# A change to a kernel

A Trainium2 kernel in raw Bass. Each change is traced through the code before it is run; then its result is given, and at the end why.

## The inputs

From the reference program:

~~~python
D_MODEL = 1024
BATCH = 1
SEQ = 512
DEPTH = 1
CHUNK = 128
A_HEADS = 4
A_HEAD_DIM = 128
A_WIDTH = A_HEADS * A_HEAD_DIM
POOL_WINDOWS = (2, 4, 8, 16)
B_GROUP_DIM = 128
B_WIDTH = len(POOL_WINDOWS) * B_GROUP_DIM
C_WIDTH = 512
CONV_WIDTH = 3
N_BRANCH = 3
IN_SPLIT_SIZES = (A_WIDTH, A_WIDTH, B_WIDTH, C_WIDTH, C_WIDTH, C_WIDTH, N_BRANCH * D_MODEL)
IN_COLS = sum(IN_SPLIT_SIZES)
_FF_RAW = -(-8 * D_MODEL // 3)
D_FF = -(-_FF_RAW // 256) * 256
N_MOD = 6
EPS = 1e-6
kernel_name = "hybrid_gmlp_pool_conv_gated_trunk"
_drawn_inputs = setup_inputs
def setup_inputs(seed: int = 0) -> dict:
    key = jax.random.key(seed)
    ks = jax.random.split(key, 24)
    f32 = jnp.float32
    nrm = lambda k, shape, scale: (jax.random.normal(k, shape, f32) * scale).astype(f32)
    L, D = DEPTH, D_MODEL
    return {
        "x": nrm(ks[0], (BATCH, SEQ, D), 1.0),
        "c": nrm(ks[1], (BATCH, D), 1.0),
        "w_mod": nrm(ks[2], (L, D, N_MOD * D), 0.5 * D ** -0.5),
        "b_mod": nrm(ks[3], (L, N_MOD * D), 0.02),
        "g_mix": 1.0 + nrm(ks[4], (L, D), 0.05),
        "w_in": nrm(ks[5], (L, D, IN_COLS), D ** -0.5),
        "gm_ln_g": 1.0 + nrm(ks[6], (L, A_WIDTH), 0.05),
        "gm_ln_b": nrm(ks[7], (L, A_WIDTH), 0.02),
        "gm_w_s": nrm(ks[8], (L, A_HEADS, CHUNK, CHUNK), CHUNK ** -0.5),
        "gm_b_s": 1.0 + nrm(ks[9], (L, A_HEADS, CHUNK), 0.05),
        "w_pa": nrm(ks[10], (L, A_WIDTH, D), A_WIDTH ** -0.5),
        "pool_w": nrm(ks[11], (L, len(POOL_WINDOWS), B_GROUP_DIM, B_GROUP_DIM), B_GROUP_DIM ** -0.5),
        "pool_scale": 1.0 + nrm(ks[12], (L, B_WIDTH), 0.1),
        "w_pb": nrm(ks[13], (L, B_WIDTH, D), B_WIDTH ** -0.5),
        "conv_w": nrm(ks[14], (L, CONV_WIDTH, C_WIDTH), CONV_WIDTH ** -0.5),
        "w_pc": nrm(ks[15], (L, C_WIDTH, D), C_WIDTH ** -0.5),
        "w_o": nrm(ks[16], (L, D, D), D ** -0.5),
        "g_ffn": 1.0 + nrm(ks[17], (L, D), 0.05),
        "w_13": nrm(ks[18], (L, D, 2 * D_FF), D ** -0.5),
        "w_2": nrm(ks[19], (L, D_FF, D), D_FF ** -0.5),
        "g_final": 1.0 + nrm(ks[20], (D,), 0.05),
    }
def setup_inputs(seed=0):
    import zlib
    import numpy as np
    out = dict(_drawn_inputs(seed))
    spreads = {}
    factors = {'gm_ln_g': 8.0, 'gm_ln_b': 42.775, 'gm_b_s': 8.0, 'pool_scale': 3.924, 'g_ffn': 4.259}
    for name, (base, spread) in spreads.items():
        noise = np.random.default_rng([zlib.crc32(name.encode()), seed]).standard_normal(out[name].shape)
        drawn = base * np.exp(spread * noise) if base else spread * noise
        out[name] = __import__('jax').numpy.asarray(drawn.astype(out[name].dtype))
    for name, factor in factors.items():
        out[name] = (out[name] * factor).astype(out[name].dtype)
    return out
~~~

## The kernel

This version passes the check below. Parts that the changes do not touch are left out, as marked.

~~~python
import concourse.bass as bass
from concourse import mybir
from contextlib import ExitStack
fp32 = mybir.dt.float32
fp32r = mybir.dt.float32r
ALU = mybir.AluOpType
ACT = mybir.ActivationFunctionType
P = 128
D = 1024
SEQ = 512
TT = SEQ // P
KD = D // P
HEADS = 4
WIDTH = 512
KW = WIDTH // P
WINDOWS = (2, 4, 8, 16)
DFF = 2816
KF = DFF // P
EPS = 1e-6
RING = 4
SLOT = 1024
BIG = 3 * KW * P
PAD = 16
# ... lines 24 to 28 left out
N_C = N_CONV + 12
N_WO = N_C + 4 * KD
N_UP = N_WO + KD
N_DOWN = N_UP + 2 * KF
N_END = N_DOWN + KF
AHEAD = 2
V_C, V_GMIX, V_GFFN, V_PSC, V_CONV, V_LNG, V_LNB, V_END = 0, 8, 16, 24, 28, 40, 44, 48
YA, YB, YC, MERGED = 0, 4, 8, 12
# ... lines 37 to 39 left out
def build(nc, x, c, w_mod, b_mod, g_mix, w_in, gm_ln_g, gm_ln_b, gm_w_s, gm_b_s, w_pa, pool_w,
          pool_scale, w_pb, conv_w, w_pc, w_o, g_ffn, w_13, w_2, g_final, out):
    ctx = ExitStack()
    with ctx:
        def sb(name, shape, dt=fp32):
            return ctx.enter_context(nc.sbuf_tensor(name, shape, dt))
        def sem(name):
            return ctx.enter_context(nc.semaphore(name))
        x_tok = sb("x_tok", [P, TT, D])
# ... lines 49 to 51 left out
        h_hi = sb("h_hi", [P, KD, SEQ], fp32r)
        h_lo = sb("h_lo", [P, KD, SEQ], fp32r)
# ... lines 54 to 58 left out
        pads = sb("pads", [P, 3, PAD + SEQ])
        tmp = sb("tmp", [P, D])
        ident = sb("ident", [P, P])
        ones = sb("ones", [P, P])
        rows = sb("rows", [P, P])
        vec = sb("vec", [P, V_END])
        c_act = sb("c_act", [P, KD])
        a1 = sb("a1", [P, KD])
        b1 = sb("b1", [P, KD])
        cols2 = sb("cols2", [P, 2, KD])
        a2 = sb("a2", [P, KD])
# ... lines 70 to 75 stand in the diff
        mv = sb("mv", [P, TT, 2])
        fix = sb("fix", [P, PAD])
        ws_raw = mod_w[:, 0:512]
# ... lines 79 to 86 left out
        h2_tmp = mod_w[:, 0:1024]
        gfin_row = mod_w[:, 1024:2048]
        x1n = [mod_w[:, 1024:2048], pads[:, :, :].rearrange("p a b -> p (a b)")[:, 0:D]]
# ... lines 90 to 95 left out
        ps = [ctx.enter_context(nc.psum_tensor(f"bank{i}", [P, 512], fp32)) for i in range(8)]
        s_x = [sem(f"x_landed{t}") for t in range(TT)]
        s_vec = sem("vectors_landed")
        s_cl = sem("c_landed")
        s_small = sem("branch_weights_landed")
# ... lines 101 to 106 stand in the diff
        s_whi = sem("slab_hi_ready")
        s_wlo = sem("slab_lo_ready")
        s_used = sem("slab_used")
        s_vect = sem("vectors_transposed")
        s_vecsb = sem("vectors_in_sbuf")
        s_c = sem("c_act_ready")
        s_ssq = sem("squares_summed")
        s_ms = sem("mean_squares_ready")
        s_rstd = sem("rstd_ready")
# ... lines 116 to 124 left out
        s_hhi = sem("h_hi_ready")
        s_hlo = sem("h_lo_ready")
# ... lines 127 to 136 left out
        s_first = sem("first_stage_tile_ready")
# ... lines 138 to 152 left out
        s_y = sem("branch_products_read")
        s_m = sem("merged_ready")
        s_mhi = sem("merged_hi_ready")
        s_mlo = sem("merged_lo_ready")
        s_wo = sem("mixed_ready")
        s_x1 = sem("x1_ready")
        s_x1n = sem("x1_normed")
        s_x1t = sem("x1_transposed")
        s_h2a = sem("h2_read_act")
        s_h2d = sem("h2_read_dve")
        s_h2hi = sem("h2_hi_ready")
        s_h2lo = sem("h2_lo_ready")
        s_a = sem("silu_ready")
        s_g = sem("hidden_ready")
        s_ghi = sem("hidden_hi_ready")
        s_glo = sem("hidden_lo_ready")
# ... lines 169 to 175 stand in the diff
        b_mod_m = b_mod.rearrange("o (m n) -> o m n", m=6)
        w_13_k = w_13.rearrange("(k p) n -> p k n", p=P)
        w_p_k = [w.rearrange("(k p) n -> p k n", p=P) for w in (w_pa, w_pb, w_pc)]
        def raw(n, width=SLOT):
            return raw_w[:, slot_at(n):slot_at(n) + width]
        def hi(n, width=SLOT):
            return w_hi[:, slot_at(n):slot_at(n) + width]
        def lo(n, width=SLOT):
# ... lines 184 to 189 stand in the diff
            def early(*values):
                for v in values:
                    sp.compute_val(v)
            def load(n, dst, src, it=None, step=RING):
                if n >= RING:
                    sp.wait_ge(s_wlo, n - 3 if it is None else it * step + (n - 3))
                return sp.dma_start(dst, src)
            def load_cols(n, w_k, col, it=None, step=RING):
                if it is not None:
                    early(col * 4, it * step + (n - 3))
                load(n, raw(n).rearrange("p (k n) -> p k n", k=KD), w_k[:, :, bass.ds(col, P)],
# ... lines 201 to 227 stand in the diff
            load_cols(N_XB + 1, w_in_k, COL_XB + P)
            sp.wait_ge(s_acc, KD)
            sp.dma_start(ws_raw.rearrange("p (h s) -> p h s", h=HEADS),
                         gm_w_s.rearrange("h t s -> t h s")).then_inc(s_small, 16)
            sp.dma_start(pool_sb.rearrange("p (g d) -> p g d", g=4),
# ... lines 233 to 253 left out
            with sp.Fori(1, KD) as j:
                load_cols(N_C, w_in_k, j * P + COL_GATE, j)
                col = j * P - P
# ... lines 257 to 278 left out
            sp.wait_ge(s_mlo, KD)
            sp.wait_ge(s_mhi, KD)
            for t in range(TT):
                sp.dma_start(x_tok[:, t, :], x[t * P:(t + 1) * P, :]).then_inc(s_x[t], 16)
# ... lines 283 to 288 left out
            sp.wait_ge(s_x1t, 2 * TT)
            sp.dma_start(gfin_row, g_final.rearrange("(o n) -> o n", o=1).broadcast_to((P, D))).then_inc(s_gfin, 16)
            for k in range(KF):
# ... lines 292 to 298 stand in the diff
        @block.gpsimd
        def _(pool):
            nc.gpsimd.memset(mod_b[:, :, :], 0.0).then_inc(s_zero, 1)
            nc.gpsimd.memset(ident[:, :], 0.0).then_inc(s_zero, 1)
            pool.wait_ge(s_zero, 2)
            nc.gpsimd.affine_select(out=ident[:, :], in_=ident[:, :], compare_op=ALU.not_equal, fill=1.0,
                                    base=0, pattern=[[-1, P]], channel_multiplier=1).then_inc(s_const, 1)
# ... lines 306 to 308 left out
            for i in range(PAD):
                last = nc.gpsimd.memset(recip[:, i:i + 1], 1.0 / (i + 1))
            last.then_inc(s_const, 1)
            pool.wait_ge(s_const, 2)
            steps = 0
            def inverse_root(i, t, width, source, scale):
                nonlocal steps
                nc.gpsimd.tensor_scalar(ms[:, i, t:t + width], source, scale, EPS, ALU.mult, ALU.add)\
                    .then_inc(s_ms, 1)
                steps += 1
                pool.wait_ge(s_ms, steps)
                return nc.gpsimd.tensor_tensor(rstd[:, i, t:t + width], ms[:, i, t:t + width],
                                               half[:, t:t + width], ALU.pow)
# ... lines 322 to 328 stand in the diff
                                        ALU.subtract).then_inc(s_wlo, 1)
            pool.wait_ge(s_small, 48)
            nc.gpsimd.affine_select(out=ws_raw.rearrange("p (h s) -> p h s", h=HEADS),
                                    in_=ws_raw.rearrange("p (h s) -> p h s", h=HEADS),
                                    compare_op=ALU.is_ge, fill=0.0, base=0,
# ... lines 334 to 343 stand in the diff
                big = n >= N_C + 3 and n <= N_WO - 1 and (n - N_C) % 4 == 3
                s = n % RING
                before = 16 * (n // RING + 1)
                each = 16
                if s == 0:
                    first = (N_C + 3) // RING
                    extra = min(max(n // RING + 1 - first, 0), KD) * 32
                    before += extra
                    if it is not None and big:
                        each = 48
                act.wait_ge(s_raw[s], before if it is None else it * each + before)
                if n >= RING:
# ... lines 356 to 368 stand in the diff
                if t >= 1:
                    act.wait_ge(s_ssq, t)
                nc.scalar.activation(tmp[:, :], x_tok[:, t, :], ACT.Square,
                                     accum_out=ssq[:, i, t:t + 1]).then_inc(s_ssq, 1)
            def x_copy(t):
                act.wait_ge(s_xt, 2 * t + 1)
                nc.scalar.activation(x_tok[:, t, 0:512], ps[2 * (t % 3)][:, :], ACT.Copy).then_inc(s_xta, 1)
# ... lines 376 to 384 stand in the diff
                act.wait_ge(s_ab, k + 1)
                act.wait_ge(s_xtd, TT)
                act.wait_ge(s_xta, TT)
                if k >= 2:
                    act.wait_ge(s_hlo, k - 1)
                buf = tmp[:, (k % 2) * 512:(k % 2 + 1) * 512]
                nc.scalar.activation(buf.rearrange("p (t s) -> p t s", t=TT), x_tok[:, :, k * P:(k + 1) * P],
                                     ACT.Identity, bias=b1[:, k:k + 1], scale=a1[:, k:k + 1]).then_inc(s_h, 1)
                act.wait_ge(s_h, k + 1)
                nc.scalar.activation(h_hi[:, k, :], buf, ACT.Copy).then_inc(s_hhi, 1)
# ... lines 395 to 417 left out
            def yb_hi(g):
                act.wait_ge(s_pm, g + 1)
                nc.scalar.activation(act_hi[:, YB + g, :], ps[7][:, :], ACT.Copy,
                                     scale=vec[:, V_PSC + g:V_PSC + g + 1]).then_inc(s_ybhi, 1)
# ... lines 422 to 445 left out
            with act.Fori(0, KD) as j:
# ... lines 447 to 456 left out
                nc.scalar.activation(act_hi[:, bass.ds(j + MERGED, 1), :], merge[0], ACT.Copy).then_inc(s_mhi, 1)
                gate_copy(1, 1, j)
            for n in range(N_WO + AHEAD, N_UP):
                split_hi(n)
            def square1(t):
                act.wait_ge(s_x1, t + 1)
                if t >= 2:
# ... lines 464 to 469 stand in the diff
                    act.wait_ge(s_h2lo, t)
                for k in range(4):
                    last = nc.scalar.activation(h2_tmp[:, k * P:(k + 1) * P], ps[2 * t][:, k * P:(k + 1) * P],
                                                ACT.Identity, bias=cols2[:, 0, k:k + 1], scale=a2[:, k:k + 1])
                last.then_inc(s_h2a, 1)
            def h2_high(t):
                act.wait_ge(s_h2a, t + 1)
                act.wait_ge(s_h2d, t + 1)
                nc.scalar.activation(h_hi[:, :, t * P:(t + 1) * P], h2_tmp.rearrange("p (k s) -> p k s", k=KD),
                                     ACT.Copy).then_inc(s_h2hi, 1)
            square1(0)
            h2_part(0)
            square1(1)
# ... lines 483 to 493 stand in the diff
            split_hi(N_UP + 3)
            h2_high(3)
            def silu(f, it=None):
                act.wait_ge(s_used, N_UP + 2 * f + 1 if it is None else it * 4 + (N_UP + 2 * f + 1))
                if it is not None:
                    act.wait_ge(s_g, it * 2 + (f - 1))
                nc.scalar.activation(pads[:, f, 0:512], ps[2 * f][:, :], ACT.Silu).then_inc(s_a, 1)
            def hidden_hi(f, it=None):
                act.wait_ge(s_g, f + 1 if it is None else it * 2 + (f + 1))
                at = f if it is None else bass.ds(it * 2 + f, 1)
                nc.scalar.activation(act_hi[:, at, :], tmp[:, f * 512:(f + 1) * 512], ACT.Copy).then_inc(s_ghi, 1)
# ... lines 505 to 510 left out
            with act.Fori(1, KF // 2) as i:
                for f in range(2):
                    n = N_UP + 2 * f
                    split_hi(n + AHEAD, it=i)
                    silu(f, i)
                    split_hi(n + 1 + AHEAD, it=i)
# ... lines 517 to 528 stand in the diff
            def link(ins, meanwhile=None):
                part["steps"] += 1
                ins.then_inc(s_dve, 1)
                if meanwhile:
                    meanwhile()
                n = part["first"] + part["steps"]
                dve.wait_ge(s_dve, n if part["it"] is None else part["it"] * part["each"] + n)
            def split_lo(n, it=None, step=RING, width=SLOT):
                dve.wait_ge(s_whi, n + 1 if it is None else it * step + (n + 1))
                nc.vector.tensor_tensor(lo(n, width), raw(n, width), hi(n, width).bitcast(fp32),
                                        ALU.subtract).then_inc(s_wlo, 1)
            dve.wait_ge(s_vect, 1)
            nc.vector.tensor_copy(vec[:, 0:KD], ps[6][:, 0:KD]).then_inc(s_vecsb, 1)
            def x_copy(t):
                dve.wait_ge(s_xt, 2 * t + 2)
                nc.vector.tensor_copy(x_tok[:, t, 512:1024], ps[2 * (t % 3) + 1][:, :]).then_inc(s_xtd, 1)
            def x_norm(t):
# ... lines 546 to 563 stand in the diff
                nc.vector.tensor_copy(b1[:, k:k + 1], ps[7][:, 0:1])
# ... lines 565 to 590 stand in the diff
            for t in range(TT):
                dve.wait_ge(s_vg, t + 1)
                link(nc.vector.bn_stats(stats[:, t, :], v_tok[t]))
                nc.vector.bn_aggr(mv[:, t, :], stats[:, t, :]).then_inc(s_mv, 1)
            def v_norm():
                dve.wait_ge(s_lnr, 1)
                for t in range(TT):
                    nc.vector.tensor_scalar(v_tok[t], v_tok[t], mv[:, t, 0:1], rstd[:, 1, t:t + 1],
                                            ALU.subtract, ALU.mult).then_inc(s_vn, 1)
            def pool(g):
                win = WINDOWS[g]
                dve.wait_ge(s_xb, g + 1)
                src = 0
                for lev in range(g + 1):
                    lag = 1 << lev
                    dst = 1 + lev % 2
                    link(nc.vector.tensor_tensor(pads[:, dst, PAD:PAD + SEQ], pads[:, src, PAD:PAD + SEQ],
                                                 pads[:, src, PAD - lag:PAD + SEQ - lag], ALU.add))
                    src = dst
# ... lines 610 to 622 left out
            def bias_rows():
                dve.wait_ge(s_rs, 1)
                for h in range(HEADS):
                    last = nc.vector.scalar_tensor_tensor(
# ... lines 627 to 681 left out
            with dve.Fori(0, KD) as j:
# ... lines 683 to 692 left out
                for b in range(3):
# ... lines 694 to 701 left out
                    if b == 2:
                        nc.vector.tensor_tensor(merge[0], merge[0], merge[1], ALU.add).then_inc(s_m, 1)
                dve.wait_ge(s_mhi, j + 1)
                nc.vector.tensor_tensor(act_lo[:, bass.ds(j + MERGED, 1), :], merge[0],
                                        act_hi[:, bass.ds(j + MERGED, 1), :].bitcast(fp32),
                                        ALU.subtract).then_inc(s_mlo, 1)
                dve.wait_ge(s_red, j * 2 + (KD + 2))
                nc.vector.tensor_copy(cols2[:, 1, bass.ds(j, 1)], ps[3][:, 0:1]).then_inc(s_ab, 1)
            assert part["steps"] == links
            part.update(it=None, first=part["first"] + KD * links, steps=0)
            dve.wait_ge(s_ab, 3 * KD)
            link(nc.vector.scalar_tensor_tensor(out=a2[:, :], in0=cols2[:, 1, :], scalar=1.0,
                                                in1=vec[:, V_GFFN:V_GFFN + KD], op0=ALU.add, op1=ALU.mult))
# ... lines 715 to 731 stand in the diff
                dve.wait_ge(s_x[t], 32)
                residual(t, s_wo, N_UP, gate_row[0], s_x1)
            def x1_norm(t):
                dve.wait_ge(s_rstd, TT + t + 1)
                nc.vector.tensor_scalar(x1n[t % 2], x_tok[:, t, :], rstd[:, 2, t:t + 1], None, ALU.mult)\
                    .then_inc(s_x1n, 1)
            def h2_part(t):
                dve.wait_ge(s_x1t, 2 * t + 2)
                if t >= 1:
                    dve.wait_ge(s_h2lo, t)
                for k in range(4, KD):
                    last = nc.vector.tensor_scalar(h2_tmp[:, k * P:(k + 1) * P],
                                                   ps[2 * t + 1][:, (k - 4) * P:(k - 3) * P],
                                                   a2[:, k:k + 1], cols2[:, 0, k:k + 1], ALU.mult, ALU.add)
# ... lines 746 to 770 stand in the diff
            h2_low(3)
            def hidden(f, it=None):
                dve.wait_ge(s_used, N_UP + 2 * f + 2 if it is None else it * 4 + (N_UP + 2 * f + 2))
                dve.wait_ge(s_a, f + 1 if it is None else it * 2 + (f + 1))
                nc.vector.tensor_tensor(tmp[:, f * 512:(f + 1) * 512], ps[2 * f + 1][:, :], pads[:, f, 0:512],
                                        ALU.mult).then_inc(s_g, 1)
            def hidden_low(f, it=None):
                dve.wait_ge(s_ghi, f + 1 if it is None else it * 2 + (f + 1))
                at = slice(f, f + 1) if it is None else bass.ds(it * 2 + f, 1)
                nc.vector.tensor_tensor(act_lo[:, at, :], tmp[:, f * 512:(f + 1) * 512],
                                        act_hi[:, at, :].bitcast(fp32), ALU.subtract).then_inc(s_glo, 1)
# ... lines 782 to 797 left out
            def out_tile(t):
                dve.wait_ge(s_rstd, 2 * TT + t + 1)
                for q in range(2):
                    part_x = x_tok[:, t, q * 512:(q + 1) * 512]
                    nc.vector.scalar_tensor_tensor(out=part_x, in0=part_x, scalar=rstd[:, 3, t:t + 1],
                                                   in1=gfin_row[:, q * 512:(q + 1) * 512],
                                                   op0=ALU.mult, op1=ALU.mult).then_inc(s_o, 1)
            for t in range(TT):
# ... lines 806 to 812 stand in the diff
                nc.tensor.matmul(dst, w[0], m[0], start=start, stop=False)
                nc.tensor.matmul(dst, w[1], m[0], start=False, stop=False)
                return nc.tensor.matmul(dst, w[0], m[1], start=False, stop=stop)
            def weights(n, a, width=P):
                return hi(n, BIG if n % RING == 0 else SLOT)[:, a:a + width], \
                    lo(n, BIG if n % RING == 0 else SLOT)[:, a:a + width]
            def slab_ready(n, it=None, step=RING):
                pe.wait_ge(s_whi, n + 1 if it is None else it * step + (n + 1))
                pe.wait_ge(s_wlo, n + 1 if it is None else it * step + (n + 1))
            def hT(k, a=0, b=SEQ):
                return h_hi[:, k, a:b], h_lo[:, k, a:b]
            def acts(k, a=0, b=SEQ):
                return act_hi[:, k, a:b], act_lo[:, k, a:b]
            def project(n, bank, it=None, a=0, b=SEQ, used=True):
                slab_ready(n, it)
                for k in range(KD):
                    last = three(ps[bank][:, a:b], weights(n, k * P), hT(k, a, b), k == 0, k == KD - 1)
                if used:
                    last.then_inc(s_used, 1)
# ... lines 832 to 834 left out
            def row(dst, bias, m):
                return nc.tensor.matmul(dst, ones[:, :], mod_acc[:, bias, m * P:(m + 1) * P],
                                        start=True, stop=True)
            def reduce1(k):
                pe.wait_ge(s_acc, k + 1)
                if k >= 1:
                    pe.wait_ge(s_ab, k)
                column(ps[7][:, 0:1], k % 2, 0)
                column(ps[7][:, 1:2], k % 2, 1).then_inc(s_red, 1)
# ... lines 844 to 855 stand in the diff
                    pe.wait_ge(s_xtd, 1)
                for q in range(2):
                    for i in range(4):
                        k = 4 * q + i
                        last = nc.tensor.transpose(ps[2 * (t % 3) + q][:, i * P:(i + 1) * P],
                                                   x_tok[:, t, k * P:(k + 1) * P], ident[:, :])
                    last.then_inc(s_xt, 1)
            pe.wait_ge(s_vecsb, 2)
# ... lines 864 to 866 left out
            def product(k, i):
                if i < TT:
                    return (h_hi[:, k, i * P:(i + 1) * P], h_lo[:, k, i * P:(i + 1) * P]), \
                        weights(k, V0, 512)
                return weights(k, (i - 4) * P), hT(k)
            for k in range(KD):
                pe.wait_ge(s_whi, k + 1)
                pe.wait_ge(s_hhi, k + 1)
                if k < KD - 1:
# ... lines 876 to 885 left out
                    pe.wait_ge(s_hlo, k + 1)
                    for i in range(7):
                        w, m = product(k, i)
                        last = nc.tensor.matmul(ps[i][:, :], w[0] if i >= TT else w[1],
# ... lines 890 to 899 stand in the diff
                for h in range(HEADS):
                    last = nc.tensor.transpose(ps[6][:, h * P:(h + 1) * P], ws_raw[:, h * P:(h + 1) * P],
                                               ident[:, :])
                last.then_inc(s_wst, 1)
# ... lines 904 to 914 left out
            def gate_tokens(h):
# ... lines 916 to 920 left out
                for t in range(TT):
                    last = nc.tensor.matmul(ps[6][:, t * P:(t + 1) * P], v_tok[t][:, h * P:(h + 1) * P],
# ... lines 923 to 946 left out
            with pe.Fori(0, KD) as j:
# ... lines 948 to 957 left out
                for b, first in enumerate((YA, YB, YC)):
                    for k in range(KW):
                        last = three(ps[5 + b][:, :], weights(N_C + 3, (b * KW + k) * P), acts(first + k),
                                     k == 0, k == KW - 1)
                    last.then_inc(s_yp if b < 2 else s_used, 1)
# ... lines 963 to 966 left out
                row(ps[4][:, 0:P], 1, 1).then_inc(s_red, 1)
            def token_product(n, k, t, first, last):
                for q in range(2):
# ... lines 970 to 986 stand in the diff
                last.then_inc(s_used, 1)
            def x1_transpose(t):
                pe.wait_ge(s_x1n, t + 1)
                for q in range(2):
                    for i in range(4):
                        k = 4 * q + i
                        last = nc.tensor.transpose(ps[2 * t + q][:, i * P:(i + 1) * P],
# ... lines 994 to 1008 stand in the diff
                pe.wait_ge(s_h2a, 2)
                pe.wait_ge(s_h2lo, 2)
                for i in range(2):
                    project(N_UP + 2 * m + i, 2 * m + i, a=0, b=2 * P, used=False)
                if m == 0:
                    x1_transpose(TT - 1)
            pe.wait_ge(s_h2lo, TT)
# ... lines 1016 to 1023 left out
            for k in range(KF - 4):
                slab_ready(N_DOWN + k)
                for t in (2, 3, 0, 1):
                    if k == 0 and t == 0:
                        pe.wait_ge(s_a, KF)
                        pe.wait_ge(s_g, KF)
# ... lines 1030 to 1045 stand in the diff
            "w_13", "w_2"}
def kernel(**inputs):
    import numpy as np
# ... lines 1049 to 1062 left out
~~~

## The check

Each version is built for the chip and then run in the instruction-level simulator with its race detector on. The run must end, and the outputs must be finite and agree with the reference within bounds. A version can fail by a data race, a semaphore race, a deadlock, NaN or inf, wrong values, a read of memory that it has not written, or a refusal by the build. The simulator fills memory that was never written with NaN and refuses most reads of bytes that still belong to an earlier tile.

## Change 1, to the kernel above

~~~diff
--- before.py
+++ after.py
@@ -70,6 +70,7 @@
         recip = sb("recip", [P, PAD])
         half = sb("half", [P, TT])
         ssq = sb("ssq", [P, 3, TT])
+        ssq_last = sb("ssq_last", [P, 6])
         ms = sb("ms", [P, 4, TT])
         rstd = sb("rstd", [P, 4, TT])
         stats = sb("stats", [P, TT, 6])
@@ -101,6 +102,7 @@
         s_gfin = sem("gfinal_landed")
         s_raw = [sem(f"raw_landed{i}") for i in range(RING)]
         s_mod = [sem(f"mod_landed{i}") for i in range(2)]
+        s_mod2 = [sem(f"mod_second_half_landed{i}") for i in range(2)]
         s_out = sem("out_stored")
         s_const = sem("constants_ready")
         s_zero = sem("zeros_ready")
@@ -169,7 +171,9 @@
         s_yp = sem("branch_projected")
         s_dn = sem("ffn_out_ready")
         s_x2 = sem("x2_ready")
+        s_xg = sem("x2_times_g_ready")
         s_o = sem("out_ready")
+        s_ol = sem("last_half_ready")
         s_dve = sem("vector_step")
         w_in_k = w_in.rearrange("(k p) n -> p k n", p=P)
         w_mod_k = w_mod.rearrange("(k p) (m n) -> p k m n", p=P, m=6)
@@ -184,6 +188,9 @@
             return w_lo[:, slot_at(n):slot_at(n) + width]
         def mod_slot(i):
             return mod_w[:, i * 2048:(i + 1) * 2048].rearrange("p (k m n) -> p k m n", k=KD, m=2)
+        def tile_low(engine, t):
+            engine.tensor_tensor(h_lo[:, :, t * P:(t + 1) * P], h2_tmp.rearrange("p (k s) -> p k s", k=KD),
+                                 h_hi[:, :, t * P:(t + 1) * P].bitcast(fp32), ALU.subtract).then_inc(s_h2lo, 1)
         block = ctx.enter_context(nc.Block())
         @block.sync
         def _(sp):
@@ -201,27 +208,35 @@
                      it, step).then_inc(s_raw[n % RING], 16)
             def load_rows(n, w, k):
                 load(n, raw(n), w[k * P:(k + 1) * P, :]).then_inc(s_raw[n % RING], 16)
-            def load_mod_w(buf, i, which, col):
+            def load_mod_w(buf, i, which, col, k0=0, k1=KD):
                 for m in range(2):
-                    sp.dma_start(mod_slot(buf)[:, :, m, :], w_mod_k[:, :, which + m, bass.ds(col, P)])\
-                        .then_inc(s_mod[i], 16)
+                    sp.dma_start(mod_slot(buf)[:, k0:k1, m, :], w_mod_k[:, k0:k1, which + m, bass.ds(col, P)])\
+                        .then_inc((s_mod2 if k0 else s_mod)[i], 16)
             def load_mod_b(i, which, col):
                 sp.dma_start(mod_b[0:1, i, :].rearrange("o (m n) -> o m n", m=2),
                                     b_mod_m[:, which:which + 2, bass.ds(col, P)]).then_inc(s_mod[i], 16)
             def load_first(k):
                 load(k, raw(k)[:, 0:896], w_in[k * P:(k + 1) * P, 128:1024]).then_inc(s_raw[k % RING], 16)
-            load_mod_w(0, 0, 0, 0)
+            load_mod_w(0, 0, 0, 0, 0, KD // 2)
+            load_mod_w(0, 0, 0, 0, KD // 2)
             sp.dma_start(x_tok[:, 0, :], x[0:P, :]).then_inc(s_x[0], 16)
             sp.wait_ge(s_zero, 1)
             load_mod_b(0, 0, 0)
             for t in range(1, TT):
                 sp.dma_start(x_tok[:, t, :], x[t * P:(t + 1) * P, :]).then_inc(s_x[t], 16)
+            for dst, src in ((V_GMIX, g_mix), (V_GFFN, g_ffn), (V_PSC, pool_scale), (V_CONV, conv_w),
+                             (V_LNG, gm_ln_g), (V_LNB, gm_ln_b)):
+                src = src.rearrange("o (k p) -> (o k) p", p=P)
+                sp.dma_start(rows[dst - KD:dst - KD + src.shape[0], :], src).then_inc(s_vec, 16)
             load_first(0)
             for k in range(1, KD):
                 if k >= 2:
+                    sp.wait_ge(s_dve, (KD - 1) * (k - 2) + KD // 2)
+                load_mod_w(k % 2, k % 2, 0, k * P, 0, KD // 2)
+                load_mod_b(k % 2, 0, k * P)
+                if k >= 2:
                     sp.wait_ge(s_acc, k - 1)
-                load_mod_w(k % 2, k % 2, 0, k * P)
-                load_mod_b(k % 2, 0, k * P)
+                load_mod_w(k % 2, k % 2, 0, k * P, KD // 2)
                 load_first(k)
             load_cols(N_U0, w_in_k, COL_U)
             load_cols(N_XB, w_in_k, COL_XB)
@@ -292,7 +307,10 @@
                 load_rows(N_DOWN + k, w_2, k)
             for t in range(TT):
                 for q in range(2):
-                    sp.wait_ge(s_o, 2 * t + q + 1)
+                    if t < TT - 1 or q == 0:
+                        sp.wait_ge(s_o, 2 * t + q + 1)
+                    else:
+                        sp.wait_ge(s_ol, 1)
                     sp.dma_start(out[t * P:(t + 1) * P, q * 512:(q + 1) * 512],
                                  x_tok[:, t, q * 512:(q + 1) * 512]).then_inc(s_out, 16)
             sp.wait_ge(s_out, 16 * 2 * TT)
@@ -322,7 +340,13 @@
             for t in range(TT):
                 pool.wait_ge(s_ssq, t + 1)
                 inverse_root(0, t, 1, ssq[:, 0, t:t + 1], 1.0 / D).then_inc(s_rstd, 1)
+            def h_low(k):
+                pool.wait_ge(s_hhi, k + 1)
+                nc.gpsimd.tensor_tensor(h_lo[:, k, :], tmp[:, (k % 2) * 512:(k % 2 + 1) * 512],
+                                        h_hi[:, k, :].bitcast(fp32), ALU.subtract).then_inc(s_hlo, 1)
             for n in range(N_U0 + 1):
+                if n >= 1:
+                    h_low(n - 1)
                 width = 896 if n < N_U0 else SLOT
                 pool.wait_ge(s_whi, n + 1)
                 nc.gpsimd.tensor_tensor(lo(n, width), raw(n, width), hi(n, width).bitcast(fp32),
@@ -334,10 +358,29 @@
                                     pattern=[[0, HEADS], [-1, P]], channel_multiplier=1).then_inc(s_mask, 1)
             pool.wait_ge(s_mv, TT)
             inverse_root(1, 0, TT, mv[:, :, 1], 1.0).then_inc(s_lnr, 1)
-            for i, base in ((1, TT), (2, 2 * TT)):
-                for t in range(TT):
+            def last_root(i, first):
+                nonlocal steps
+                t = TT - 1
+                pool.wait_ge(s_ssq, first)
+                nc.gpsimd.tensor_scalar(ssq[:, i, t:t + 1], ssq_last[:, 2 * i:2 * i + 1], 1.0 / D, EPS,
+                                        ALU.mult, ALU.add).then_inc(s_ms, 1)
+                steps += 1
+                pool.wait_ge(s_ms, steps)
+                pool.wait_ge(s_ssq, first + 1)
+                nc.gpsimd.tensor_scalar(ms[:, i + 1, t:t + 1], ssq_last[:, 2 * i + 1:2 * i + 2], 1.0 / D,
+                                        ssq[:, i, t:t + 1], ALU.mult, ALU.add).then_inc(s_ms, 1)
+                steps += 1
+                pool.wait_ge(s_ms, steps)
+                nc.gpsimd.tensor_tensor(rstd[:, i + 1, t:t + 1], ms[:, i + 1, t:t + 1], half[:, t:t + 1],
+                                        ALU.pow).then_inc(s_rstd, 1)
+            for i, base in ((1, TT), (2, 2 * TT + 1)):
+                for t in range(TT - 1):
                     pool.wait_ge(s_ssq, base + t + 1)
                     inverse_root(i + 1, t, 1, ssq[:, i, t:t + 1], 1.0 / D).then_inc(s_rstd, 1)
+                    if i == 1 and t >= 1:
+                        pool.wait_ge(s_h2hi, t)
+                        tile_low(nc.gpsimd, t - 1)
+                last_root(i, base + TT)
         @block.scalar
         def _(act):
             def split_hi(n, it=None, step=RING, width=SLOT):
@@ -356,13 +399,6 @@
                     act.wait_ge(s_used, n - 3 if it is None else it * step + (n - 3))
                 nc.scalar.activation(hi(n, width), raw(n, width), ACT.Copy).then_inc(s_whi, 1)
             act.dma_start(c_rows, c.rearrange("o (k p) -> (o k) p", p=P)).then_inc(s_cl, 16)
-            for dst, src in ((V_GMIX, g_mix.rearrange("o (k p) -> (o k) p", p=P)),
-                             (V_GFFN, g_ffn.rearrange("o (k p) -> (o k) p", p=P)),
-                             (V_PSC, pool_scale.rearrange("o (k p) -> (o k) p", p=P)),
-                             (V_CONV, conv_w.rearrange("w (k p) -> (w k) p", p=P)),
-                             (V_LNG, gm_ln_g.rearrange("o (k p) -> (o k) p", p=P)),
-                             (V_LNB, gm_ln_b.rearrange("o (k p) -> (o k) p", p=P))):
-                act.dma_start(rows[dst - KD:dst - KD + src.shape[0], :], src).then_inc(s_vec, 16)
             act.wait_ge(s_vecsb, 1)
             nc.scalar.activation(c_act[:, :], vec[:, V_C:V_C + KD], ACT.Silu).then_inc(s_c, 1)
             def square(t, i):
@@ -376,9 +412,8 @@
             for t in range(TT):
                 act.wait_ge(s_x[t], 16)
                 square(t, 0)
-                if t >= 2:
-                    x_copy(t - 2)
-            x_copy(2)
+            for t in range(3):
+                x_copy(t)
             split_hi(0, width=896)
             x_copy(3)
             def h_block(k):
@@ -464,6 +499,11 @@
                     act.wait_ge(s_x1t, 2 * (t - 1))
                 nc.scalar.activation(x1n[t % 2], x_tok[:, t, :], ACT.Square,
                                      accum_out=ssq[:, 1, t:t + 1]).then_inc(s_ssq, 1)
+            def square1_last(q):
+                act.wait_ge(s_x1, TT + q)
+                act.wait_ge(s_x1t, 2 * (TT - 2))
+                nc.scalar.activation(x1n[1][:, q * 512:(q + 1) * 512], x_tok[:, TT - 1, q * 512:(q + 1) * 512],
+                                     ACT.Square, accum_out=ssq_last[:, 2 + q:3 + q]).then_inc(s_ssq, 1)
             def h2_part(t):
                 act.wait_ge(s_x1t, 2 * t + 1)
                 if t >= 1:
@@ -483,11 +523,12 @@
             h2_high(0)
             h2_part(1)
             square1(2)
+            h2_high(1)
             split_hi(N_UP)
-            h2_high(1)
+            square1_last(0)
             split_hi(N_UP + 1)
-            square1(3)
             h2_part(2)
+            square1_last(1)
             h2_high(2)
             split_hi(N_UP + 2)
             h2_part(3)
@@ -517,12 +558,21 @@
                     hidden_hi(f, i)
             for n in range(N_DOWN + AHEAD, N_END):
                 split_hi(n)
-            for t in range(TT):
+            for t in range(TT - 1):
                 act.wait_ge(s_x2, t + 1)
                 if t >= 1:
-                    act.wait_ge(s_ssq, 2 * TT + t)
+                    act.wait_ge(s_ssq, 2 * TT + 1 + t)
                 nc.scalar.activation(pads[:, 0:2, 0:512], x_tok[:, t, :].rearrange("p (a b) -> p a b", a=2),
                                      ACT.Square, accum_out=ssq[:, 2, t:t + 1]).then_inc(s_ssq, 1)
+            act.wait_ge(s_ssq, 3 * TT)
+            for q in range(2):
+                act.wait_ge(s_x2, TT + q)
+                nc.scalar.activation(pads[:, q, 0:512], x_tok[:, TT - 1, q * 512:(q + 1) * 512],
+                                     ACT.Square, accum_out=ssq_last[:, 4 + q:5 + q]).then_inc(s_ssq, 1)
+            act.wait_ge(s_xg, 2)
+            act.wait_ge(s_rstd, 3 * TT)
+            nc.scalar.activation(x_tok[:, TT - 1, 512:D], tmp[:, 512:D], ACT.Copy,
+                                 scale=rstd[:, 3, TT - 1:TT]).then_inc(s_ol, 1)
         @block.vector
         def _(dve):
             part = {"first": 0, "each": 0, "it": None, "steps": 0}
@@ -546,18 +596,20 @@
                 dve.wait_ge(s_rstd, t + 1)
                 nc.vector.tensor_scalar(x_tok[:, t, :], x_tok[:, t, :], rstd[:, 0, t:t + 1], None, ALU.mult)\
                     .then_inc(s_xn, 1)
-            def mod_pair(v, buf, i, it=None, landed=None, meanwhile=None):
+            def mod_pair(v, buf, i, it=None, landed=None, landed2=None, meanwhile=None):
                 dve.wait_ge(s_mod[i], landed)
                 if it is not None or v >= 2:
                     dve.wait_ge(s_red, v - 1 if it is None else it * 2 + (v - 1))
                 acc = mod_acc[:, i, :]
                 piece = mod_w[:, buf * 2048:(buf + 1) * 2048].rearrange("p (k n) -> p k n", k=KD)
                 for k in range(KD):
+                    if k == KD // 2 and landed2 is not None:
+                        dve.wait_ge(s_mod2[i], landed2)
                     ins = nc.vector.scalar_tensor_tensor(out=acc, in0=piece[:, k, :], scalar=c_act[:, k:k + 1],
                                                          in1=acc if k else mod_b[:, i, :],
                                                          op0=ALU.mult, op1=ALU.add)
                     if k < KD - 1:
-                        link(ins, meanwhile if k == KD // 2 else None)
+                        link(ins, (meanwhile or {}).get(k))
                 ins.then_inc(s_acc, 1)
             def columns1(k):
                 dve.wait_ge(s_red, k + 1)
@@ -565,26 +617,21 @@
                 nc.vector.scalar_tensor_tensor(out=a1[:, k:k + 1], in0=ps[7][:, 1:2], scalar=1.0,
                                                in1=vec[:, V_GMIX + k:V_GMIX + k + 1],
                                                op0=ALU.add, op1=ALU.mult).then_inc(s_ab, 1)
-            def h_low(k):
-                dve.wait_ge(s_hhi, k + 1)
-                nc.vector.tensor_tensor(h_lo[:, k, :], tmp[:, (k % 2) * 512:(k % 2 + 1) * 512],
-                                        h_hi[:, k, :].bitcast(fp32), ALU.subtract).then_inc(s_hlo, 1)
             dve.wait_ge(s_c, 1)
-            mod_pair(0, 0, 0, landed=48)
+            mod_pair(0, 0, 0, landed=48, landed2=32, meanwhile={3: lambda: x_norm(0), 5: lambda: x_norm(1)})
+            x_norm(2)
+            x_copy(0)
             dve.wait_ge(s_vect, 2)
             nc.vector.tensor_copy(vec[:, KD:V_END], ps[6][:, KD:V_END]).then_inc(s_vecsb, 1)
-            x_norm(0)
+            x_norm(3)
             dve.wait_ge(s_vecsb, 2)
             columns1(0)
             for t in range(1, TT):
-                x_norm(t)
-                x_copy(t - 1)
-            x_copy(TT - 1)
-            for k in range(KD - 1):
-                v = k + 1
-                mod_pair(v, v % 2, v % 2, landed=48 * (v // 2 + 1), meanwhile=lambda: h_low(k))
-                columns1(v)
-            h_low(KD - 1)
+                x_copy(t)
+            for v in range(1, KD):
+                mod_pair(v, v % 2, v % 2, landed=48 * (v // 2 + 1), landed2=32 * (v // 2 + 1),
+                         meanwhile={2: lambda: columns1(v - 1)} if v >= 2 else None)
+            columns1(KD - 1)
             dve.wait_ge(s_wlo, N_U0 + 1)
             split_lo(N_U0 + 1)
             split_lo(N_U0 + 2)
@@ -715,17 +762,21 @@
             for n in range(N_WO + AHEAD, N_UP):
                 split_lo(n)
             def residual(t, done, used, row, ready):
-                if t < TT - 1:
-                    dve.wait_ge(done, t + 1)
-                else:
-                    dve.wait_ge(s_used, used)
+                dve.wait_ge(done, t + 1)
                 if t >= 1:
                     dve.wait_ge(ready, t)
                 for q in range(2):
-                    ins = nc.vector.tensor_tensor(tmp[:, q * 512:(q + 1) * 512], ps[2 * t + q][:, :],
-                                                  row[:, q * 512:(q + 1) * 512], ALU.mult)
-                link(ins)
-                nc.vector.tensor_tensor(x_tok[:, t, :], x_tok[:, t, :], tmp[:, :], ALU.add).then_inc(ready, 1)
+                    cols = slice(q * 512, (q + 1) * 512)
+                    if t == TT - 1 and q == 1:
+                        dve.wait_ge(s_used, used)
+                    ins = nc.vector.tensor_tensor(tmp[:, cols], ps[2 * t + q][:, :], row[:, cols], ALU.mult)
+                    if t == TT - 1:
+                        link(ins)
+                        nc.vector.tensor_tensor(x_tok[:, t, cols], x_tok[:, t, cols], tmp[:, cols], ALU.add)\
+                            .then_inc(ready, 1)
+                if t < TT - 1:
+                    link(ins)
+                    nc.vector.tensor_tensor(x_tok[:, t, :], x_tok[:, t, :], tmp[:, :], ALU.add).then_inc(ready, 1)
             def x1_tile(t):
                 if t == 0:
                     dve.wait_ge(s_row, 2 * KD)
@@ -746,25 +797,22 @@
                 last.then_inc(s_h2d, 1)
             def h2_low(t):
                 dve.wait_ge(s_h2hi, t + 1)
-                nc.vector.tensor_tensor(h_lo[:, :, t * P:(t + 1) * P], h2_tmp.rearrange("p (k s) -> p k s", k=KD),
-                                        h_hi[:, :, t * P:(t + 1) * P].bitcast(fp32), ALU.subtract)\
-                    .then_inc(s_h2lo, 1)
+                tile_low(nc.vector, t)
             x1_tile(0)
             x1_norm(0)
             x1_tile(1)
             h2_part(0)
             x1_norm(1)
-            h2_low(0)
             x1_tile(2)
             h2_part(1)
+            x1_norm(2)
             split_lo(N_UP)
-            x1_norm(2)
-            h2_low(1)
             x1_tile(3)
+            h2_part(2)
             split_lo(N_UP + 1)
-            h2_part(2)
+            dve.wait_ge(s_h2lo, 2)
+            h2_low(2)
             x1_norm(3)
-            h2_low(2)
             split_lo(N_UP + 2)
             h2_part(3)
             split_lo(N_UP + 3)
@@ -806,7 +854,15 @@
                 residual(t, s_dn, N_END, gate_row[1], s_x2)
                 if t >= 1:
                     out_tile(t - 1)
-            out_tile(TT - 1)
+            dve.wait_ge(s_x2, TT + 1)
+            for q in range(2):
+                cols = slice(q * 512, (q + 1) * 512)
+                nc.vector.tensor_tensor(tmp[:, cols], x_tok[:, TT - 1, cols], gfin_row[:, cols], ALU.mult)\
+                    .then_inc(s_xg, 1)
+            dve.wait_ge(s_xg, 1)
+            dve.wait_ge(s_rstd, 3 * TT)
+            nc.vector.tensor_scalar(x_tok[:, TT - 1, 0:512], tmp[:, 0:512], rstd[:, 3, TT - 1:TT], None, ALU.mult)\
+                .then_inc(s_o, 1)
         @block.tensor
         def _(pe):
             def three(dst, w, m, start, stop):
@@ -844,12 +900,13 @@
             pe.wait_ge(s_const, 2)
             pe.wait_ge(s_cl, 16)
             nc.tensor.transpose(ps[6][:, 0:KD], c_rows, ident[0:KD, 0:KD]).then_inc(s_vect, 1)
-            pe.wait_ge(s_vec, 6 * 16)
-            pe.wait_ge(s_vecsb, 1)
-            nc.tensor.transpose(ps[6][:, KD:V_END], rows[0:V_END - KD, :],
-                                ident[0:V_END - KD, 0:V_END - KD]).then_inc(s_vect, 1)
-            reduce1(0)
             for t in range(TT):
+                if t == 2:
+                    pe.wait_ge(s_vec, 6 * 16)
+                    pe.wait_ge(s_vecsb, 1)
+                    nc.tensor.transpose(ps[6][:, KD:V_END], rows[0:V_END - KD, :],
+                                        ident[0:V_END - KD, 0:V_END - KD]).then_inc(s_vect, 1)
+                    reduce1(0)
                 pe.wait_ge(s_xn, t + 1)
                 if t == 3:
                     pe.wait_ge(s_xta, 1)
@@ -890,10 +947,16 @@
                                                 m[1] if i >= TT else m[0], start=False, stop=False)
                     last.then_inc(s_used, 1)
                 else:
+                    for i in range(7):
+                        w, m = product(k, i)
+                        nc.tensor.matmul(ps[i][:, :], w[0], m[0], start=False, stop=False)
                     pe.wait_ge(s_wlo, k + 1)
                     pe.wait_ge(s_hlo, k + 1)
                     for i in range(7):
-                        three(ps[i][:, :], *product(k, i), False, True).then_inc(s_first if i < 6 else s_used, 1)
+                        w, m = product(k, i)
+                        nc.tensor.matmul(ps[i][:, :], w[1], m[0], start=False, stop=False)
+                        nc.tensor.matmul(ps[i][:, :], w[0], m[1], start=False, stop=True)\
+                            .then_inc(s_first if i < 6 else s_used, 1)
             def ws_transpose():
                 pe.wait_ge(s_mask, 1)
                 pe.wait_ge(s_ug, 3)
@@ -970,17 +1033,26 @@
                     ins = three(ps[2 * t + q][:, :], acts(k, t * P, (t + 1) * P), weights(n, q * 512, 512),
                                 first, last)
                 return ins
+            def last_tile(n, kk, first, done):
+                t = TT - 1
+                for q in range(2):
+                    for k in range(kk - 4, kk):
+                        last = three(ps[2 * t + q][:, :], acts(first + k, t * P, SEQ),
+                                     weights(n + k, q * 512, 512), False, k == kk - 1)
+                        if q == 1:
+                            last.then_inc(s_used, 1)
+                    if q == 0:
+                        last.then_inc(done, 1)
             for k in range(4):
                 slab_ready(N_WO + k)
                 pe.wait_ge(s_mlo, k + 1)
-                for t in range(TT):
+                for t in (0, 3, 2, 1):
                     if k == 0 and t == 0:
                         pe.wait_ge(s_sig, 3 * KD)
                     if k == 0 and t == 1:
                         pe.wait_ge(s_ab, 3 * KD)
+                    if k == 0 and t == 2:
                         pe.wait_ge(s_row, 2 * KD)
-                    if k == 0 and t == 2:
-                        pe.wait_ge(s_y, 3 * KD - 2)
                     if k == 0 and t == 3:
                         pe.wait_ge(s_y, 3 * KD)
                     last = token_product(N_WO + k, MERGED + k, t, k == 0, False)
@@ -994,15 +1066,15 @@
                                                    x1n[t % 2][:, k * P:(k + 1) * P], ident[:, :])
                     last.then_inc(s_x1t, 1)
             for t in range(TT):
-                for k in range(4, KD):
-                    if t == 0:
-                        slab_ready(N_WO + k)
-                        pe.wait_ge(s_mlo, k + 1)
-                    last = token_product(N_WO + k, MERGED + k, t, False, k == KD - 1)
-                    if t == TT - 1:
-                        last.then_inc(s_used, 1)
                 if t < TT - 1:
+                    for k in range(4, KD):
+                        if t == 0:
+                            slab_ready(N_WO + k)
+                            pe.wait_ge(s_mlo, k + 1)
+                        last = token_product(N_WO + k, MERGED + k, t, False, k == KD - 1)
                     last.then_inc(s_wo, 1)
+                else:
+                    last_tile(N_WO, KD, MERGED, s_wo)
                 if t >= 1:
                     x1_transpose(t - 1)
             for m in range(2):
@@ -1030,16 +1102,14 @@
                     pe.wait_ge(s_glo, k + 1)
                     last = token_product(N_DOWN + k, k, t, k == 0, False)
                 last.then_inc(s_used, 1)
-            for t in range(TT):
+            for t in range(TT - 1):
                 for k in range(KF - 4, KF):
                     if t == 0:
                         slab_ready(N_DOWN + k)
                         pe.wait_ge(s_glo, k + 1)
                     last = token_product(N_DOWN + k, k, t, False, k == KF - 1)
-                    if t == TT - 1:
-                        last.then_inc(s_used, 1)
-                if t < TT - 1:
-                    last.then_inc(s_dn, 1)
+                last.then_inc(s_dn, 1)
+            last_tile(N_DOWN, KF, 0, s_dn)
 _INS = ["x", "c", "w_mod", "b_mod", "g_mix", "w_in", "gm_ln_g", "gm_ln_b", "gm_w_s", "gm_b_s", "w_pa",
         "pool_w", "pool_scale", "w_pb", "conv_w", "w_pc", "w_o", "g_ffn", "w_13", "w_2", "g_final"]
 _SQUEEZE = {"x", "w_mod", "w_in", "gm_w_s", "gm_b_s", "w_pa", "pool_w", "w_pb", "conv_w", "w_pc", "w_o",
~~~

### Trace

1. Hunks in order.
- `ssq_last` [P,6] and semaphores `s_mod2[0..1]`, `s_xg`, `s_ol` are new. `tile_low` writes `h_lo` from `h2_tmp` and `h_hi`.
- SP: `w_mod` slabs load in two halves, the small vectors move here from ACT, and the last output half waits on `s_ol`.
- Pool: `h_low(k)`, `last_root` and `tile_low` for tiles 0 and 1 are added.
- ACT: x copies come after the squares. The last tile squares in halves. A final scaled copy is new.
- DVE: `mod_pair` takes `landed2` and a dict. x norms and `columns1` move, `residual(3)` is split, and the final multiply precedes the scale.
- PE: the vector transpose moves to t == 2, the k == 7 branch is split, token order is (0,3,2,1), and `last_tile` is new.

2. Can the early half reload overwrite bytes still being read? For pair k, SP waits `(KD - 1) * (k - 2) + KD // 2`: 4 at k=2, 18 at k=4, 39 at k=7. A pair makes 7 links, and the other printed first-phase items (`x_norm`, `x_copy`, `columns1`) make none. Count 7(k-2)+4 is therefore completion of instruction 3 of pair k-2. Pieces 0..3 and `mod_b[:, i, :]`, read at instruction 0, are free. The second half waits `s_acc` k-1, the end of that pair.

3. Are the landing counts exact? `s_mod[i]` gets 2*16+16 = 48 per use, and `s_mod2[i]` gets 32. For v=0 the waits are 48 and 32; for v=5, 144 and 96; for v=7, 192 and 128. The next first half on the same semaphore is issued after instruction 3 of the older pair, which has already passed its `s_mod` wait. The next second half follows the older pair's `s_acc`. Two DMA uses never fill one count together, which is the hazard that the Trainium skill's DMA page describes. Later calls use k0=0 and k1=KD, so all goes to `s_mod`, and its starting count is unchanged.

4. Startup order. DVE runs pair 0 with `x_norm(0)` and `x_norm(1)` inside it, then `x_norm(2)`, `x_copy(0)`, the wait on `s_vect` 2, `x_norm(3)`, `columns1(0)`. PE transposes tiles 0 and 1 on `s_xn` 1 and 2. At t=2 it waits `s_vec` 96 and `s_vecsb` 1, writes bank 6, and `reduce1(0)` needs `s_acc` 1, which precedes `x_norm(2)`. Tile 3 reuses banks 0 and 1 after `s_xta` 1 and `s_xtd` 1. ACT reaches `x_copy(0)` after four squares, none of which waits on PE. No cycle appears. The vector rows total 8+8+4+12+4+4 = 40 = V_END-KD, and the `conv_w` pattern is only renamed.

5. `columns1(v - 1)` inside pair v: can it close a cycle? It waits `s_red` v, from `reduce1(v-1)`, which needs `s_acc` v and `s_ab` v-1. The last comes from `columns1(v-2)` in pair v-1, or for v=2 from the earlier `columns1(0)`. At v=7 it handles column 6, and column 7 follows the loop. The place of `reduce1(k+1)` in PE's loop is among the left out lines. If it follows `s_hhi` k+1, that needs `s_ab` k+1 from pair k+1, whose `columns1(k)` waits on `reduce1(k)`, one PE iteration earlier.

6. `h_low` on Pool. Before lo(n) Pool needs `s_hhi` n. ACT's `h_block(k)` needs `s_hlo` k-1. SP's `load_first(7)` needs `s_wlo` 4, thus lo(3), `h_low(2)`, `h_block(2)` and `s_ab` 3 in pair 3, already loaded. Assuming N_U0 = 8 (its line is left out, but it follows from eight `load_first` slabs), `h_low` 0..7 all occur. Does a later `tmp` writer outrun Pool? DVE waits `s_wlo` N_U0+1, issued on Pool after `h_low(7)`. PE waits `s_hlo` 8 before `s_first`. The next ACT user of `tmp` is left out. The operands are all SBUF, legal for GpSimd.

7. Final k=7 products. High-high goes first with start=False onto banks opened earlier; then `s_wlo` and `s_hlo` 8, w[1]·m[0], w[0]·m[1]. Same three terms, bank 7 untouched.

8. Token order. t=0 uses banks 0,1 after `s_sig`; t=3 uses 6,7 after `s_y` 24; t=2 uses 4,5 after `s_row` 16 plus the earlier, stronger `s_y`; t=1 uses 2,3 after `s_ab`. Bank 4's row reader and bank 5's y reader are covered. The removed `3 * KD - 2` wait is subsumed because t=3 precedes t=2.

9. `last_tile(N_WO)`. q=0 fills bank 6 and raises `s_wo` to 4. q=1 fills bank 7 and raises `s_used` per slab up to N_UP. `residual(3)` reads bank 6 after `s_wo` 4, and bank 7 only after `s_used` N_UP, so PE and DVE are in different banks. `s_x1` goes to 4 and 5, matching `TT + q`.

10. The ssq counts: 4 first, then 5,6,7, halves 8,9; then 10,11,12, halves 13,14. Pool waits 5,6,7,8,9 with base 4 and 10..14 with base 9. ACT waits 10, 11 at t=1,2 (9+t), then 12. `s_rstd` ends at 8 and 12. `ssq_last` columns 2,3 and 4,5 are written before reading. The sum is q0/D+EPS+q1/D, through `ssq[:, i, 3]`, which no square writes now. Each Pool step waits on `s_ms`.

11. Middle section cycle check.
- ACT `h2_part(1)` needs `s_h2lo` 1, from Pool after root 1 and `s_h2hi` 1. `h2_high(0)` precedes it on ACT, and DVE `h2_part(0)` precedes `x1_norm(1)`.
- `square1(2)` gives `s_ssq` 7, Pool root 2, `x1_norm(2)`; Pool then waits `s_h2hi` 2 from `h2_high(1)`, whose `s_h2d` 2 came earlier on DVE.
- `split_hi(N_UP)` needs slab N_WO+4 used, from `last_tile` q=1, and PE needs only `s_x1n` 2 to get there.
- DVE then splits N_UP, runs `x1_tile(3)`, and `h2_part(2)` needs `s_x1t` 6 after `last_tile`, and `s_h2lo` 2. Closed.

12. Who increments `s_h2lo`? Pool makes 1 and 2; DVE has `dve.wait_ge(s_h2lo, 2)` before 3. `h2_tmp` is rewritten only after `s_h2lo` t on both engines. `square1_last` writes pads after `s_x1t` 4, when tile 1's transposes are done, and `x1_norm(3)` writes it after `s_rstd` 8, behind both squares.

13. Tail. `s_dn` reaches 4 at q=0; `s_x2` reaches 5. DVE writes `tmp` after `s_x2` 5, so the residual's adds have read it. DVE overwrites x_tok[3, 0:512] after `s_rstd` 12, hence after both squares; ACT overwrites the other half after `s_xg` 2 and `s_rstd` 12. `s_o` reaches 7, which is SP's wait at t=3, q=0, and `s_ol` covers q=1. An ACT Copy with a pointer scale is an ordinary ACTIVATE operand.

14. Space grows by 24 bytes per partition before padding, and the total cannot be formed. Four semaphores are added.

15. No fault was found on the printed lines. The riskiest access is the early reload of `mod_w` and `mod_b` under the Vector chain, closed by `sp.wait_ge(s_dve, (KD - 1) * (k - 2) + KD // 2)`. The next is `tmp` now read by Pool. The forecast is a pass, with that residue of doubt.

Verdict before the run: it passes the check (chance of passing: 82 in 100).

### Result

The version passed the check.

## Why change 1 passed

A near version deadlocked:

~~~text
DeadlockException: Deadlock detected!
simulate(): machine quiescent with 7 timeline(s) still parked — deadlock:
  Core 0: ACT waits for DVE, DVE waits for ACT.
  The program has branches, so an instruction said to be still to come may never run.
  Core 0: ACT is stuck at I-862 (EventSemaphore, just before kernel.py:505): x1_ready (Sem170) is 3 and must be >= 4. DVE I-1669 (TensorTensor, kernel.py:775) would add 1, but comes 3 instructions after I-1663, where DVE is stuck; 1 more instruction would add to it.
[cut]
~~~

From that version to this one:

~~~diff
--- before.py
+++ after.py
@@ -525,6 +525,6 @@
             square1(2)
             h2_high(1)
+            split_hi(N_UP)
             square1_last(0)
-            split_hi(N_UP)
             split_hi(N_UP + 1)
             h2_part(2)
~~~

The place that could break most easily is the order around tile 3's residual. ACT runs `split_hi(N_UP)` before `square1_last(0)`. That square waits `act.wait_ge(s_x1, TT + q)`, which is 4 at q = 0. The increment to 4 comes from `x1_tile(3)` on DVE, and DVE issues `split_lo(N_UP)` first, with `dve.wait_ge(s_whi, n + 1 ...)`. So `split_hi(N_UP)` must go ahead of the square. It can: it needs `s_used` N_UP-3, first met when `last_tile` uses slab N_WO+4, and PE gets there with `s_x1n` at 2.

The near version has the two lines swapped. ACT stands at the square with `x1_ready` 3, needing 4: tiles 0 to 2 have each added one. The message names DVE's TensorTensor I-1669 as the next adder, three instructions behind I-1663, where DVE is stuck. It does not name DVE's semaphore, but likely this is `s_whi` at `split_lo(N_UP)`, whose increment is in the `split_hi(N_UP)` behind the stuck ACT wait. The code's program order and waits decide the case.

On a chip. No chip run of this version is shown, and a pass in the simulator leaves that open.

The trace in hindsight. The forecast was right. Step 11 decided it: it lists what `split_hi(N_UP)` needs and that DVE "then splits N_UP, runs `x1_tile(3)`". It never sets `square1_last(0)` against `split_hi(N_UP)` on ACT, the pair whose swap deadlocks, and step 15 ranks the `mod_w` reload riskiest instead. Step 5 is false in part: "`s_ab` k+1 from pair k+1" holds for k = 1 to 6; for k = 0 it comes from the `columns1(0)` before the loop, and for k = 7 from `columns1(KD - 1)` after it. Step 5 rested on the unseen place of `reduce1(k+1)`, and step 6 on N_U0 and on the unseen next ACT user of `tmp`. The pass settles both doubts for this checker.

To carry over. When a half-tile wait is moved among slab splits on one engine, list for that wait every instruction its producer engine issues first, and check that none needs a split that stands after the wait.
